# A change to a kernel

A Trainium2 kernel in raw Bass. Each change is traced through the code before it is run; then its result is given, and at the end why.

## The inputs

From the reference program:

~~~python
D_MODEL = 1024
BATCH = 1
SEQ = 256
DEPTH = 2
LRU_WIDTH = D_MODEL // 2
LRU_HEADS = 8
LRU_HEAD_DIM = LRU_WIDTH // LRU_HEADS
CONV_WIDTH = 4
LRU_C = 8.0
RWKV_WIDTH = D_MODEL // 2
RWKV_HEAD_DIM = 64
RWKV_HEADS = RWKV_WIDTH // RWKV_HEAD_DIM
DECAY_LORA = 64
AAA_LORA = 64
GATE_LORA = 128
RWKV_IN = 3 * RWKV_WIDTH + DECAY_LORA + AAA_LORA + GATE_LORA
EVEN_IN = 2 * LRU_WIDTH + RWKV_IN
GN_EPS = 64e-5
DIFF_HEAD_DIM = 64
DIFF_HEADS = D_MODEL // (2 * DIFF_HEAD_DIM)
DIFF_V_DIM = 2 * DIFF_HEAD_DIM
QKV_DIM = 2 * DIFF_HEADS * 2 * DIFF_HEAD_DIM + DIFF_HEADS * DIFF_V_DIM
ROPE_DIM = DIFF_HEAD_DIM // 4
ROPE_THETA = 500000.0
Q_BLOCK = 128
FFN_DIM = 2816
N_EXPERTS = 8
TOP_K = 2
EXPERT_DIM = 3584
RMS_EPS = 1e-6
F32 = jnp.float32
GRID_W = 64
CTX_LEN = 256
QBLK = 128
ROPE_THETA_2 = 10000.0
EPS = 1e-6
POOL_GROUPS = 4
POOL_CH = 64
POOL_DIM = POOL_GROUPS * POOL_CH
POOL_WINDOWS = (2, 4, 8, 16)
HEAD_DIM = 64
GQA_HEADS = 12
GQA_KV_HEADS = 4
MLA_HEADS = 8
MLA_V = 64
def setup_inputs(seed=0):
    out = dict(first_inputs(seed))
    for name, value in second_inputs(seed + 1).items():
        if name != "x":
            out[name + "_2"] = value
    return out
def setup_inputs(seed=0):
    import zlib
    import numpy as np
    out = dict(_drawn_inputs(seed))
    spreads = {}
    factors = {'e_gate_a_b': 8.0,
     'e_gate_x_b': 8.0,
     'e_k_k': 4.963,
     'e_k_a': 2.825,
     'e_gn_w': 3.714,
     'e_gn_b': 3.824,
     'o_k_norm': 3.162,
     'o_lambda_q1': 2.693,
     'o_subln': 3.998,
     'ctx_2': 3.295,
     'l0_ada_b_2': 4.057,
     'l0_norm_mix_2': 5.975,
     'l0_norm_ffn_2': 2.684,
     'l0_pool_scale_2': 5.824,
     'l0_q_gain_2': 8.0,
     'l0_k_gain_2': 8.0,
     'l1_ada_b_2': 4.533,
     'l1_norm_mix_2': 8.0,
     'l1_norm_ffn_2': 2.964,
     'l1_mla_q_a_gain_2': 8.0,
     'l1_mla_kv_a_gain_2': 8.0,
     'l1_mla_w_uq_2': 4.619,
     'l1_mla_q_gain_2': 8.0,
     'l1_mla_k_gain_2': 8.0,
     'l1_na_q_gain_2': 8.0,
     'l1_na_k_gain_2': 8.0,
     'l1_na_rpb_2': 40.765}
    for name, (base, spread) in spreads.items():
        noise = np.random.default_rng([zlib.crc32(name.encode()), seed]).standard_normal(out[name].shape)
        drawn = base * np.exp(spread * noise) if base else spread * noise
        out[name] = jnp.asarray(drawn.astype(out[name].dtype))
    for name, factor in factors.items():
        out[name] = (out[name] * factor).astype(out[name].dtype)
    return out
~~~

## The kernel

This version passes the check below. Parts that the changes do not touch are left out, as marked.

~~~python
import math
import numpy as np
import concourse.bass as bass
from concourse import mybir
from contextlib import ExitStack
P = 128
D = 1024
KD = D // P
T = 256
NT = T // P
F_FFN = 2816
N_EXP = 8
# ... lines 13 to 44 left out
N_STREAM = N_SLOTS_PADDED + N_EXP * NB_EXP
# ... lines 46 to 48 left out
CAP = P
MAX_VISITS = N_EXP + 3
# ... lines 51 to 77 left out
def program(nc, x_in, ctx_in, pos_in, pack_in, const_in, band_in, bias_in, stream_in, out):
# ... lines 79 to 85 left out
    MUL, ADD, SUB, MAX, MIN = ALU.mult, ALU.add, ALU.subtract, ALU.max, ALU.min
    ctx = ExitStack()
    with ctx:
# ... lines 89 to 103 left out
        with nc.sbuf_tensor("arena", [P, ARENA], f32) as arena:
# ... lines 105 to 108 left out
        r_mid = sb("r_mid", PARTS0 - LOW, f32r)
# ... lines 110 to 112 left out
        def sem(name):
            if name not in sems:
                sems[name] = ctx.enter_context(nc.semaphore(name))
            return sems[name]
# ... lines 117 to 148 left out
        counts = {}
        def step(eng, ins, name):
            ins.then_inc(sem(name), 1)
            counts[name] = counts.get(name, 0) + 1
            eng.wait_ge(sem(name), counts[name])
# ... lines 154 to 331 left out
        def down_pe(pe, f, at, i, first, last, marks=False):
# ... lines 333 to 336 left out
            for j in range(tiles):
                for hf in range(2):
# ... lines 339 to 341 left out
                    pe.matmul(dst, h_hi, hi, start=first, stop=False)
# ... lines 343 to 347 left out
        def blocks_pe(pe, f, ph, t0, b0, nb, spread, rest=None):
# ... lines 349 to 356 left out
            with pe.Fori(0, loops) as it:
# ... lines 358 to 366 left out
        def split_act(act, f, at, i, first=0, end=3):
            r, turn, blk = at
            if first == 0:
                act.wait_ge(f["ready"][r], turn * 16 + 16)
            for part in range(first, min(end, 2)):
# ... lines 372 to 385 left out
        def blocks_act(act, f, ph, t0, b0, nb):
# ... lines 387 to 395 left out
            with act.Fori(0, loops) as it:
# ... lines 397 to 400 left out
        def split_dve(dve, f, at, i, first=0, end=3):
            r, turn, blk = at
            for part in range(first, end):
# ... lines 404 to 422 left out
        def blocks_dve(dve, f, ph, t0, b0, nb, spread):
# ... lines 424 to 432 left out
            with dve.Fori(0, loops) as it:
# ... lines 434 to 465 left out
        def first_weights_pool(pool):
            split_dve(pool, swiglu, ffn_at("e_ffn", 0, 0), 0, 1, 2)
            pool.wait_ge(sem("pack_in"), 32)
            for v in range(N_EXP - 1, MAX_VISITS - 1):
                pool.dma_start(y_rows[v * P:(v + 1) * P, :], const[:, 0:D]).then_inc(sem("moe_rows_in"), 16)
# ... lines 471 to 507 left out
        def out_tile_pe(pe, n0, lhs, j, first, last):
            for hfs in ((0,), (1,)) if last else ((0, 1),):
                for k in range(KD):
                    n = n0 + k // 3
                    if first and k % 3 == 0:
# ... lines 513 to 799 left out
            def S(ins, name="dve_step"):
                step(dve, ins, name)
# ... lines 802 to 837 left out
            def S(ins, name="dve_step"):
                step(dve, ins, name)
# ... lines 840 to 866 left out
        def lru_gelu_pool(pool):
            def S(ins, name="pool_step"):
                step(pool, ins, name)
# ... lines 870 to 873 left out
            S(pool.tensor_tensor(gelu, gelu, g, MUL), "pool_out")
            pool.wait_ge(sem("lru_act"), 5)
            S(pool.tensor_tensor(y, y, gelu, MUL), "pool_out")
# ... lines 877 to 897 left out
        def lru_gelu_act(act):
            act.wait_ge(sem("pool_out"), 1)
# ... lines 900 to 912 left out
            def S(ins, name="dve_step"):
                step(dve, ins, name)
# ... lines 915 to 1162 left out
        def rwkv_act(act):
            for j in range(NT):
                act.wait_ge(sem("rw_tm"), j + 1)
                act.wait_ge(sem("pool_out"), 1)
# ... lines 1167 to 1186 left out
            def S(ins, name="dve_step"):
                step(dve, ins, name)
# ... lines 1189 to 1216 left out
            def S(ins, name="dve_step"):
                step(dve, ins, name)
# ... lines 1219 to 1244 left out
        def rwkv_out_pe(pe):
# ... lines 1246 to 1263 left out
            pe.wait_ge(sem("pool_out"), 2)
# ... lines 1265 to 1277 left out
            def S(ins, name="dve_step"):
                step(dve, ins, name)
# ... lines 1280 to 1406 left out
        def diff_cols_dve(dve):
            def S(ins, name="dve_step"):
                step(dve, ins, name)
# ... lines 1410 to 1416 left out
            c2 = float(np.float32(2.0 * math.pi - c1))
# ... lines 1418 to 1439 left out
            def S(ins, name="dve_step"):
                step(dve, ins, name)
# ... lines 1442 to 1585 left out
            for n in range(N_DU + 3):
                if n < N_DU:
                    scores(n)
                if n < ADA_1:
                    ada_pe(pe, 1, n, n + 1)
                if n == N_DU:
                    idle_pe(pe, 1, 6)
                if 0 <= n - 2 < N_DU:
                    turn(n - 2)
                if 0 <= n - 3 < N_DU:
                    values(n - 3)
            ada_pe(pe, 1, ADA_1, ADA_SLOTS)
            for j in range(NT):
                pe.wait_ge(sem("df_on"), j + 1)
                for c in range(8):
                    at = (c % 2) * T + j * P
                    ins = pe.transpose(psum[:, c // 2, at:at + P], dO[:, j, c * P:(c + 1) * P], ident)
            ins.then_inc(sem("mix_tr"), 1)
            ada_tr_pe(pe, 1)
            pe.wait_ge(sem("mix_fm"), 2)
            pe.wait_ge(sem("mix_fm_act"), 1)
            out_split_pe(pe, o_split, None, {(1, 1, BY_BANK): lambda: route_turn_pe(pe, 0), (1, 1, 6): lambda: route_logits_pe(pe, 0)})
        logit = sm("logit", 17)
        top = sm("top", 16)
        topf = sm("topf", 4)
        gts = sm("gts", 4)
        oneh = sm("oneh", 8)
        over, rank = sm("over", 8), sm("rank", 8)
        topi = sb("topi", 16, u32)
        plan_i = ar(9888, 16).bitcast(i32)
        plan_f = sm("plan_f", 16)
        xe = ar(6144, KD * CAP, "p (k s) -> p k s", k=KD)
        pick = parts(7168, NT * CAP, "p (j s) -> p j s", j=NT)
        giveT = parts(7680, NT * CAP, "p (j t) -> p j t", j=NT)
        row_parts = parts(2048, 4096, "p (k t) -> p k t", k=KD)
        oute_hi = parts(7936, D, "p (h n) -> p h n", h=2)
        oute_lo = [row_parts[:, 2 * h:2 * h + 2, 0:T] for h in range(2)]
        oute = ar(7936, D)
        gate_s, gate_next = sm("gate_s", 1), sm("gate_next", 1)
        NV = MAX_VISITS + 1
        tables = mat("gate_x")
        before = tables[:, 0:P]
        vsel, vpos, vwgt = [tables[:, P + 2 * NV * i:P + 2 * NV * (i + 1)] for i in range(3)]
        sel, pos, wgt = [t[:, 0:2 * N_EXP].rearrange("p (e j) -> p e j", j=NT) for t in (vsel, vpos, vwgt)]
        firsts = tables[:, 256:272].rearrange("p (j e) -> p j e", j=NT)
        gates, chosen = tables[:, 272:280], tables[:, 280:296]
        ss_rest, root_bias = sm("ss_rest", 1), sm("root_bias", 1)
# ... lines 1633 to 1639 stand in the diff
        back_i = ar(9912, 2 * NT).bitcast(i32)
        back_f = ar(9916, 2 * NT)
        back_at, back_ok, back_tmp = [ar(9920 + 2 * NV * i, 2 * NV) for i in range(3)]
        back_zero = ar(9008, 512)
        back_x = [ar(6144, D), oute]
        slot_x = ar(0, D)
        token_of = tables[:, 296:302].rearrange("p (j n) -> p j n", j=NT)
        slot_rstd, slot_index = ar(9908, 1), ar(9910, 1).bitcast(i32)
        PAIRS = NB_EXP // 2
        wp_hi, wp_lo = [parts(O_SPLIT + i * 4 * D, 4 * D, "p (q n) -> p q n", q=1) for i in range(2)]
        e_silu, e_h = [ar(10240 + 2 * CAP * i, 2 * CAP) for i in range(2)]
        eh_hi, eh_lo = [parts(10752 + 2 * CAP * i, 2 * CAP, "p (b t) -> p b t", b=2) for i in range(2)]
        tot = ar(9856, 8)
        which = ar(10144, 24, "p (n e) -> p n e", e=N_EXP)
        which_tmp = ar(10168, 48, "p (n e) -> p n e", e=N_EXP)
        CTX_AT = 3
        def chunks_at(p):
            return [2 * (p - GATHER_AT), 2 * (p - GATHER_AT) + 1] if 0 <= p - GATHER_AT < KD // 2 else []
        def ctx_parts_at(p):
            return [(p - CTX_AT, j) for j in range(NT)] if 0 <= p - CTX_AT < KD else []
        def steps_of(w, k, n=1):
            at = k * P
            if k < 6:
                return w[:, 0:3 * D].rearrange("p (m e) -> p m e", m=4)[:, :, at:at + n * P]
            return w[:, 3 * D:4 * D].rearrange("p (m e) -> p m e", m=4)[:, :, at - 6 * P:at + (n - 6) * P]
        def gate_up_of(r):
            return ring[:, r * SLOT:r * SLOT + 4 * D].rearrange("p (b e) -> p b e", b=2)
        def down_of(r):
            return ring[:, r * SLOT + 4 * D:(r + 2) * SLOT].rearrange("p (b e) -> p b e", b=2)
        def piece_of(r, q):
            if q < 4:
                return gate_up_of(r).rearrange("p b (g e) -> p (b g) e", g=2)[:, :, 2 * q * P:2 * (q + 1) * P]
            return down_of(r)[:, q - 4, :]
        gate_up = psum[:, 6, :].rearrange("p (b g n) -> p b g n", b=2, g=2)
        def moe_at(v, p):
            return 2 * (p % 2), v * G_EXP + p // 2, v * PAIRS + p
        def moe_more(eng):
            eng.wait_ge(sem("moe_plan"), 1)
            return eng.value_load(plan_i[0:1, 12:13], min_val=N_EXP - 1, max_val=MAX_VISITS - 1)
        def moe_count(eng):
            eng.wait_ge(sem("moe_plan"), 1)
            return eng.value_load(plan_i[0:1, 0:1], min_val=N_EXP, max_val=MAX_VISITS)
        def moe_pick_rows_pe(pe, dst, k):
            for j in range(NT):
                ins = pe.matmul(dst, xn[:, j, k * P:(k + 1) * P], pick[:, j, :].bitcast(f32), start=(j == 0), stop=(j == NT - 1))
            return ins
        def moe_gather_pe(pe, v):
            pe.wait_ge(sem("moe_pick"), v + 1)
            for half in range(2):
                for c in range(4):
                    k = 4 * half + c
                    ins = moe_pick_rows_pe(pe, psum[:, 4 + half, c * CAP:(c + 1) * CAP], k)
                ins.then_inc(sem("moe_gather"), 1)
        def moe_gate_up_pe(pe, at, first=False):
            r, turn, pair = at
            for k in range(KD):
                if first and k % 4 == 0:
                    pe.wait_ge(sem("moe_xe"), k // 4 + 1)
                if first and k == 0:
                    pe.wait_ge(sem("moe_w_lo"), 1)
                elif k == (2 if first else 0):
# ... lines 1701 to 1754 left out
        def route_tables_dve(dve):
            def S(ins, name="dve_step"):
                step(dve, ins, name)
            S(dve.tensor_scalar(before, cst("causal"), 0.0, None, ALU.is_lt))
            for dst in (vsel, vpos, vwgt):
                S(dve.memset(dst[:, 2 * N_EXP:2 * NV], 0.0))
            router = mat("router").rearrange("p (k e) -> p k e", k=KD)
            S(dve.tensor_tensor(router, router, vec("o_ln_ffn", 0, 8).unsqueeze(2).to_broadcast([P, KD, N_EXP]), MUL))
# ... lines 1763 to 1794 left out
        def route_choice_dve(dve, j):
            def S(ins, name="dve_step"):
                step(dve, ins, name)
            iota8 = cst("iota")[:, 0:N_EXP]
# ... lines 1799 to 1806 left out
        def route_dve(dve):
            def S(ins, name="dve_step"):
                step(dve, ins, name)
# ... lines 1810 to 1822 left out
            for j in range(NT):
                S(dve.tensor_scalar(token_of[:, j, 0:1], logit[:, 16:17], float(j * P), None, ADD))
# ... lines 1825 to 1834 left out
            S(dve.tensor_copy(pos.rearrange("p e j -> p j e"), psum[:, 7, 0:16].rearrange("p (j e) -> p j e", j=NT)))
            for j in range(NT):
                ins = dve.tensor_scalar(pick[:, j, :], cst("iota"), pos[:, 0, j:j + 1], sel[:, 0, j:j + 1], ALU.is_equal, MUL)
            ins.then_inc(sem("moe_pick"), 1)
            S(dve.tensor_scalar(over, psum[:, 7, 16:24], float(CAP), None, ALU.is_gt))
            S(dve.tensor_tensor_scan(rank, cst("ones")[:, 0:N_EXP], over, 0.0, MUL, ADD))
            for n, base in ((0, N_EXP), (12, N_EXP - 1)):
                S(dve.tensor_scalar(plan_f[:, n:n + 1], rank[:, 7:8], float(base), None, ADD))
                ins = dve.tensor_copy(plan_i[:, n:n + 1], plan_f[:, n:n + 1])
                if n:
                    ins.then_inc(sem("moe_plan"), 1)
                    dve.wait_ge(sem("moe_plan"), 1)
                else:
                    S(ins)
        def moe_pe(pe):
            pe.sem_inc(sem("moe_dn"), AHEAD)
            idle_pe(pe, 1)
            route_turn_pe(pe, 1)
            pe.wait_ge(sem("moe_choice"), 1)
            pe.matmul(psum[:, 7, 0:8], before, sel[:, :, 0], start=True, stop=True)
            pe.matmul(psum[:, 7, 8:24].rearrange("p (a e) -> p a e", a=2), cst("ones"),
                      sel[:, :, 0].unsqueeze(1).to_broadcast([P, 2, N_EXP]), start=True, stop=False)
            route_logits_pe(pe, 1)
            idle_pe(pe, 1, 5)
            pe.wait_ge(sem("moe_choice"), 2)
            pe.matmul(psum[:, 7, 8:16], before, sel[:, :, 1], start=False, stop=False)
            pe.matmul(psum[:, 7, 16:24], cst("ones"), sel[:, :, 1], start=False, stop=True).then_inc(sem("moe_routed"), 1)
            idle_pe(pe, 1, 6)
            pe.wait_ge(sem("norm_xn"), 5)
            moe_gather_pe(pe, 0)
            n_more = moe_more(pe)
            moe_gate_up_pe(pe, moe_at(0, 0), True)
            moe_transpose_pe(pe, moe_at(0, 0), 0)
            moe_gate_up_pe(pe, moe_at(0, 1))
            pe.wait_ge(sem("moe_tables"), 1)
            for j in range(NT):
                pe.matmul(psum[:, 0, 0:1], pick[:, j, :].bitcast(f32), token_of[:, j, 2:3],
                          start=(j == 0), stop=(j == NT - 1))
            def visit(v, more):
                for p in range(PAIRS):
                    if p > 0 and (p + 1 < PAIRS or more):
                        if p + 1 == PAIRS:
                            pe.wait_ge(sem("moe_xe"), v + 3)
                        moe_gate_up_pe(pe, moe_at(v, p + 1))
                    moe_down_pe(pe, moe_at(v, p), p)
                    if more and p + 1 == INDEX_AT:
                        pe.wait_ge(sem("moe_pick"), v + 2)
# ... lines 1882 to 1888 stand in the diff
                if more:
                    moe_transpose_pe(pe, moe_at(v, PAIRS), 0)
                    moe_gate_up_pe(pe, moe_at(v, PAIRS + 1))
                else:
                    l0_first_pe(pe)
                pe.wait_ge(sem("moe_out_act"), 2 * v + 2)
                if more:
                    return
                for j in range(NT):
                    for hf in range(2):
                        pe.matmul(psum[:, 2 * j + hf, :], giveT[:, j, :], oute_hi[:, hf, :], start=True, stop=False)
                pe.wait_ge(sem("moe_out_dve"), 1)
                for j in range(NT):
                    for hf in range(2):
                        ins = pe.matmul(psum[:, 2 * j + hf, :], giveT[:, j, :], oute_lo[hf], start=False, stop=True)
                    ins.then_inc(sem("moe_sum"), 1)
            with pe.Fori(0, n_more) as v:
                visit(v, True)
            visit(n_more, False)
        def moe_xe_act(act, half):
            ks = slice(4 * half, 4 * half + 4)
            act.wait_ge(sem("moe_xe_own"), half + 1)
            act.activation(xe_hi[:, ks, :], xe[:, ks, :], ACT.Copy).then_inc(sem("moe_xe_hi"), 1)
        def moe_split_act(act, at, p, first=0, end=6, free=True):
            r, turn, pair = at
            for q in range(first, end):
                src = piece_of(r, q)
                if q == 0:
                    act.wait_ge(e_ready[r], turn * 32 + 32)
                if q == 4:
                    act.wait_ge(e_ready[r + 1], turn * 32 + 32)
                if q < 4:
                    if free:
                        act.wait_ge(sem("moe_gu"), 4 * pair + (q - 3))
                    dst = steps_of(wp_hi[:, 0, :], 2 * q, 2)
                else:
                    act.wait_ge(sem("moe_dn"), 2 * pair + (q - 7 + AHEAD))
                    dst = d_hi[:, 2 * (p % 2) + q - 4, :]
                act.activation(dst, src, ACT.Copy).then_inc(sem("moe_w_hi"), 1)
        def moe_stage_act(act, at, nxt, p, chunks=(), ctx_parts=(), out=None, xe_next=False, between=None):
            if nxt is not None:
                moe_split_act(act, nxt, p + 1, 0, 3)
            act.wait_ge(sem("moe_gu"), 4 * at[2] + 4)
            act.activation(e_silu.rearrange("p (b n) -> p b n", b=2), gate_up[:, :, 0, :], ACT.Silu).then_inc(sem("moe_silu"), 1)
            if xe_next:
                act.activation(xe_hi, xe, ACT.Copy).then_inc(sem("moe_xe_hi"), 1)
            if nxt is not None:
# ... lines 1936 to 1944 left out
            for src, (c, j) in zip(spare, ctx_parts):
                act.activation(hT[:, c, T + j * P:T + j * P + P], src, ACT.Identity,
                               bias=mod[0][:, c, 1:2], scale=ge(0, 0, 1, c))
            act.activation(eh_hi, psum[:, 7, 0:2 * P].rearrange("p (b t) -> p b t", b=2), ACT.Copy)\
               .then_inc(sem("moe_h_hi"), 1)
            if nxt is not None:
                moe_split_act(act, nxt, p + 1, 5, 6)
        def moe_out_act(act, v, more):
            act.wait_ge(sem("moe_dn"), v * NB_EXP + (NB_EXP + AHEAD))
            for hf in range(2):
                dst = oute[:, hf * 512:(hf + 1) * 512] if more else oute_hi[:, hf, :]
                act.activation(dst, psum[:, 4 + hf, :], ACT.Copy, scale=gate_s)\
                   .then_inc(sem("moe_out_act"), 1)
        def moe_act(act):
            route_act(act)
            moe_split_act(act, moe_at(0, 0), 0, 1, 3, False)
            act.wait_ge(sem("moe_choice"), 3)
            act.activation(gates[:, 0:2], gts[:, 2:4], ACT.Sigmoid, scale=-1.0)
            act.activation(gates[:, 2:4], gts[:, 2:4], ACT.Sigmoid).then_inc(sem("small_act"), 1)
            act.activation(junk[:, 0:2], cst("freq")[:, 0:2], ACT.Silu)
            n_more = moe_more(act)
            moe_split_act(act, moe_at(0, 0), 0, 3, 4, False)
            for half in range(2):
                moe_xe_act(act, half)
                moe_split_act(act, moe_at(0, 0), 0, 4 + half, 5 + half, False)
            moe_stage_act(act, moe_at(0, 0), moe_at(0, 1), 0)
            def visit(v, more):
                for p in range(1, PAIRS):
                    moe_stage_act(act, moe_at(v, p), moe_at(v, p + 1) if more or p + 1 < PAIRS else None, p,
                                  chunks_at(p) if more else (), () if more else ctx_parts_at(p),
                                  xe_next=more and p + 1 == PAIRS,
                                  between=(lambda: l0_piece_act(act, 0)) if not more and p + 1 == PAIRS else None)
                    if not more and p == CTX_AT + KD:
                        act.activation(l0_x[1][0], hT[:, :, T:2 * T], ACT.Copy).then_inc(sem("l0_x_hi"), 1)
                if more:
                    moe_stage_act(act, moe_at(v, PAIRS), moe_at(v, PAIRS + 1), 0, out=v)
                else:
                    l0_piece_act(act, 1)
                    moe_out_act(act, v, False)
            with act.Fori(0, n_more) as v:
                visit(v, True)
            visit(n_more, False)
        def moe_pool(pool):
            pool.wait_ge(sem("norm_xn"), 5)
            pool.dma_start(x_rows.rearrange("(j p) d -> p j d", p=P), x_tm).then_inc(sem("moe_rows_in"), 16)
            moe_weights_pool(pool)
# ... lines 1991 to 2014 stand in the diff
                    pool.indirect_dma_start(back_x[j], None, y_rows,
                                            bass.IndirectOffsetOnAxis(back_i[:, 2 * n + j:2 * n + j + 1], 0))\
                        .then_inc(sem("moe_rows_in"), 16)
        def moe_back_pool(pool):
            def S(ins, name="pool_step"):
                step(pool, ins, name)
            S(pool.memset(back_zero[0:1, :], 0.0))
            for hf in range(2):
                pool.dma_start(y_rows[BACK_NONE:BACK_NONE + 1, hf * 512:(hf + 1) * 512], back_zero[0:1, :])                    .then_inc(sem("moe_rows_in"), 16)
            visits = cst("iota")[:, 0:NV].unsqueeze(2).to_broadcast([P, NV, NT])
            def by_visit(t):
                return t.rearrange("p (v j) -> p v j", j=NT)
            S(pool.tensor_scalar(by_visit(back_at), visits, float(P), -float(BACK_NONE), MUL, ADD))
            S(pool.tensor_tensor(back_at, back_at, vpos, ADD))
            S(pool.tensor_scalar(back_ok, vpos, 0.0, None, ALU.is_ge))
            S(pool.tensor_scalar(back_tmp, vpos, float(CAP), None, ALU.is_lt))
            S(pool.tensor_tensor(back_ok, back_ok, back_tmp, MUL))
            S(pool.tensor_scalar(by_visit(back_tmp), visits, plan_f[:, 12:13], None, ALU.is_lt))
            S(pool.tensor_tensor(back_ok, back_ok, back_tmp, MUL))
            S(pool.tensor_tensor(back_ok, back_ok, vsel, MUL))
            S(pool.tensor_tensor(back_at, back_at, back_ok, MUL))
# ... lines 2036 to 2049 stand in the diff
            return dve.tensor_scalar(token_of[:, j, 2:3], cst("ones")[:, 0:1], vwgt[:, visit_col(v, j)], None, MUL)
        def moe_pick_dve(dve, v, j):
            at = visit_col(v, j)
            ins = dve.tensor_scalar(pick[:, j, :], cst("iota"), vpos[:, at], vsel[:, at], ALU.is_equal, MUL)
            if j + 1 == NT:
                ins.then_inc(sem("moe_pick"), 1)
        def moe_xe_rows_dve(dve, half):
            ks = slice(4 * half, 4 * half + 4)
            dve.wait_ge(sem("moe_gather"), half + 1)
            gain = vec("o_ln_ffn", 4 * half, 4).unsqueeze(2).to_broadcast([P, 4, CAP])
            step(dve, dve.tensor_tensor(xe[:, ks, :], psum[:, 4 + half, :].rearrange("p (c s) -> p c s", c=4), gain, MUL),
                 "moe_xe_own")
        def moe_xe_lo_dve(dve, half):
            ks = slice(4 * half, 4 * half + 4)
            dve.wait_ge(sem("moe_xe_hi"), half + 1)
            dve.tensor_tensor(xe_lo[:, ks, :], xe[:, ks, :], xe_hi[:, ks, :].bitcast(f32), SUB).then_inc(sem("moe_xe"), 1)
        def moe_split_lo(eng, at, p, first=0, end=6):
            r, turn, pair = at
            for q in range(first, end):
                src = piece_of(r, q)
                hi, lo = [steps_of(w[:, 0, :], 2 * q, 2) if q < 4 else d[:, 2 * (p % 2) + q - 4, :]
                          for w, d in ((wp_hi, d_hi), (wp_lo, d_lo))]
                eng.wait_ge(sem("moe_w_hi"), 6 * pair + (q + 1))
                ins = eng.tensor_tensor(lo, src, hi.bitcast(f32), SUB)
                if q < 2:
                    ins.then_inc(sem("moe_w_lo"), 1)
                elif q in (3, 5):
                    ins.then_inc(e_used[r + q // 4], 1)
        def moe_stage_dve(dve, at, nxt, p, xe_next=None, more=True, gate=None):
            if nxt is not None:
                moe_split_lo(dve, nxt, p + 1, 0, 3)
            moe_hidden_dve(dve, at)
            if xe_next is not None:
                dve.wait_ge(sem("moe_xe_hi"), xe_next + 3)
                dve.tensor_tensor(xe_lo, xe, xe_hi.bitcast(f32), SUB).then_inc(sem("moe_xe"), 1)
            if nxt is not None:
                moe_split_lo(dve, nxt, p + 1, 3, 5)
            dve.wait_ge(sem("moe_h_hi"), at[2] + 1)
            if p in (1, 2) and not more:
                dve.tensor_copy(giveT[:, p - 1, :], psum[:, 7, 2 * P:3 * P])
            if p == 1:
                dve.tensor_copy(gate_s, gate)
            if p == INDEX_AT and more:
                dve.tensor_copy(gate_next, psum[:, 7, 2 * P + 2:2 * P + 3])
                dve.tensor_copy(slot_rstd, psum[:, 7, 2 * P + 1:2 * P + 2])
                dve.tensor_copy(slot_index, psum[:, 7, 2 * P:2 * P + 1]).then_inc(sem("moe_tables"), 1)
            moe_hidden_lo_dve(dve)
            if nxt is not None:
                moe_split_lo(dve, nxt, p + 1, 5, 6)
        def moe_out_dve(dve, v):
            for hf in range(2):
                dve.wait_ge(sem("moe_out_act"), 2 * v + (hf + 1))
                ins = dve.scalar_tensor_tensor(oute_lo[hf], psum[:, 4 + hf, :].rearrange("p (k t) -> p k t", k=2), gate_s,
                                               oute_hi[:, hf, :].bitcast(f32).rearrange("p (k t) -> p k t", k=2), MUL, SUB)
            ins.then_inc(sem("moe_out_dve"), 1)
        def moe_weights_pool(pool):
            def S(ins, name="pool_step"):
                step(pool, ins, name)
            first, second, gap = [gates[:, 2 * i:2 * i + 2] for i in range(3)]
            pool.wait_ge(sem("small_act"), 2)
            S(pool.tensor_tensor(gap, first, second, SUB))
            for j in range(NT):
                S(pool.tensor_scalar(wgt[:, :, j], firsts[:, j, :], gap[:, j:j + 1], None, MUL))
                S(pool.tensor_scalar(chosen[:, 8 * j:8 * j + 8], sel[:, :, j], second[:, j:j + 1], None, MUL))
                S(pool.tensor_tensor(wgt[:, :, j], wgt[:, :, j], chosen[:, 8 * j:8 * j + 8], ADD))
            S(pool.tensor_copy(token_of[:, :, 1], inv_rms[:, 0:2]))
            step(pool, pool.tensor_copy(token_of[:, :, 2], vwgt[:, 0:2]), "moe_tables")
        def moe_more_visits_pool(pool):
            def S(ins, name="pool_step"):
                step(pool, ins, name)
            iota8 = cst("iota")[:, 0:N_EXP]
            extra = MAX_VISITS - N_EXP
            pool.wait_ge(sem("moe_plan"), 1)
            S(pool.tensor_tensor(rank, rank, over, SUB))
            for n in range(extra):
                S(pool.tensor_scalar(which[:, n, :], rank, float(n), None, ALU.is_equal))
                S(pool.tensor_tensor(which[:, n, :], which[:, n, :], over, MUL))
                S(pool.tensor_tensor(which_tmp[:, 0, :], which[:, n, :], iota8, MUL))
                for e in (4, 2, 1):
                    S(pool.tensor_tensor(which_tmp[:, 0, 0:e], which_tmp[:, 0, 0:e], which_tmp[:, 0, e:2 * e], ADD))
                S(pool.tensor_copy(plan_f[:, 9 + n:10 + n], which_tmp[:, 0, 0:1]))
            S(pool.tensor_copy(plan_f[:, 1:9], iota8))
            pool.tensor_copy(plan_i[:, 1:12], plan_f[:, 1:12]).then_inc(sem("moe_plan"), 1)
            pool.wait_ge(sem("moe_plan"), 2)
        def moe_more_values_pool(pool):
            def S(ins, name="pool_step"):
                step(pool, ins, name)
            extra = MAX_VISITS - N_EXP
            for dst, src in ((vsel, sel), (vpos, pos), (vwgt, wgt)):
                for n in range(extra):
                    own = which_tmp[:, 0:NT, :]
                    S(pool.tensor_tensor(own, which[:, n, :].unsqueeze(1).to_broadcast([P, NT, N_EXP]),
                                         src.rearrange("p e j -> p j e"), MUL))
# ... lines 2143 to 2149 stand in the diff
            moe_xe_rows_dve(dve, 0)
            moe_xe_rows_dve(dve, 1)
            moe_xe_lo_dve(dve, 0)
            moe_split_lo(dve, own, 0, 3, 4)
            moe_xe_lo_dve(dve, 1)
            moe_split_lo(dve, nxt, 1, 0, 2)
            moe_hidden_dve(dve, own)
            moe_split_lo(dve, nxt, 1, 2, 4)
            dve.wait_ge(sem("moe_h_hi"), 1)
            moe_hidden_lo_dve(dve)
            moe_split_lo(dve, nxt, 1, 4, 6)
        def moe_hidden_dve(dve, at):
            dve.wait_ge(sem("moe_silu"), at[2] + 1)
            dve.tensor_tensor(e_h.rearrange("p (b n) -> p b n", b=2), e_silu.rearrange("p (b n) -> p b n", b=2),
                              gate_up[:, :, 1, :], MUL).then_inc(sem("moe_h32"), 1)
        def moe_hidden_lo_dve(dve):
            dve.tensor_tensor(eh_lo, psum[:, 7, 0:2 * P].rearrange("p (b t) -> p b t", b=2), eh_hi.bitcast(f32), SUB)\
               .then_inc(sem("moe_h"), 1)
        def moe_back_dve(dve, v, i):
            n, j, hf = i // 4, i // 2 % 2, i % 2
            if i % 4 == 0:
                dve.wait_ge(sem("moe_rows_in"), v * 32 + (BACK0 + 32 * n + 32))
            cols = slice(hf * 512, (hf + 1) * 512)
            ins = dve.tensor_tensor(x_tm[:, j, cols], x_tm[:, j, cols], back_x[j][:, cols], ADD)
            if i == 3:
                ins.then_inc(sem("ctx_xn"), 1)
        def moe_dve(dve):
            route_dve(dve)
            moe_first_dve(dve)
            def visit(v, more, first=False):
                for p in range(1, PAIRS):
                    if not more and p + 1 == PAIRS:
                        l0_lo_dve(dve, 1, slice(0, KD), 1)
                    moe_stage_dve(dve, moe_at(v, p), moe_at(v, p + 1) if more or p + 1 < PAIRS else None, p,
                                  xe_next=v if more and p + 1 == PAIRS else None, more=more,
                                  gate=psum[:, 0, 0:1] if first else gate_next)
                    if p == 1 and not more:
                        for j in range(NT):
                            ins = dve.tensor_scalar(xn[:, j, :], xc_tm[:, j, :], ctx_rstd[:, j:j + 1], None, MUL)
                        ins.then_inc(sem("ctx_xn"), 1)
                    if more and p in (3, 4):
                        moe_gate_dve(dve, v + 1, p - 3)
                        moe_pick_dve(dve, v + 1, p - 3)
                    if not more and p in BACK_AT:
# ... lines 2194 to 2199 stand in the diff
                    moe_stage_dve(dve, moe_at(v, PAIRS), moe_at(v, PAIRS + 1), 0)
                else:
                    l0_piece_dve(dve, 0)
                    l0_piece_dve(dve, 1)
                    moe_out_dve(dve, v)
            visit(0, True, True)
            n_more = moe_more(dve)
            with dve.Fori(1, n_more) as v:
                visit(v, True)
            visit(n_more, False)
            for j in range(NT):
                dve.wait_ge(sem("moe_sum"), j + 1)
                step(dve, dve.tensor_tensor(x_tm[:, j, :], x_tm[:, j, :],
                                            psum[:, 2 * j:2 * j + 2, :].rearrange("p b n -> p (b n)"), ADD), "moe_x")
            dve.wait_ge(sem("x_squares"), 4 * NT)
        def spread_diag_dve(dve, layer, idx, cond, diag):
            d3 = diag.rearrange("p (c n) -> p c n", c=8)
            for c in range(8):
                ins = dve.tensor_scalar(d3[:, c, :], ident, mod[layer][:, 8 * idx + c, cond:cond + 1], None, MUL)
            step(dve, ins, "spread_diag")
        def spread_out_dve(dve, q, dst, bank=6):
            dve.wait_ge(sem("spread_ps"), q + 1)
            step(dve, dve.tensor_copy(dst, psum[:, bank:bank + 2, :].rearrange("p b n -> p (b n)")), "spread_ev")
        def spread_dve(dve, q, layer, idx, cond, dst, diag, bank=6):
            spread_diag_dve(dve, layer, idx, cond, diag)
            spread_out_dve(dve, q, dst, bank)
        def spread_pe(pe, q, diag, bank=6):
            pe.wait_ge(sem("spread_diag"), q + 1)
            for b in range(2):
                ins = pe.matmul(psum[:, bank + b, :], cst("ones"), diag[:, 512 * b:512 * b + 512], start=True, stop=True)
            ins.then_inc(sem("spread_ps"), 1)
        at_mx, at_rs, at_rc = sm("at_mx", 4), sm("at_rs", 4), sm("at_rc", 4)
        at_n = {"pe": 0, "act": 0, "dve": 0}
        def attn_slots(n):
            return range(n + 3)
        def attn_pe(pe, units, probs, pT, between={}):
            u0 = at_n["pe"]
            at_n["pe"] += len(units)
            def scores(n):
                un, b = units[n], 2 * (n % 2)
                if n >= 2:
                    pe.wait_ge(sem("at_exp"), u0 + n - 1)
                for i in range(2):
                    ins = pe.matmul(psum[:, b + i, 0:un["keys"]], un["q"][i], un["k"][i], start=True, stop=True)
                ins.then_inc(sem("at_s"), 1)
            def turn(n):
# ... lines 2246 to 2311 left out
            def S(ins, name="dve_step"):
                step(dve, ins, name)
# ... lines 2314 to 2595 left out
            def S(ins, name="dve_step"):
                step(dve, ins, name)
# ... lines 2598 to 2614 left out
            def S(ins, name="dve_step"):
                step(dve, ins, name)
# ... lines 2617 to 2980 left out
            def S(ins):
                ins.then_inc(sem("route_x"), 1)
                done[0] += 1
                pool.wait_ge(sem("route_x"), done[0])
# ... lines 2985 to 3185 left out
            def S(ins, name="dve_step"):
                step(dve, ins, name)
# ... lines 3188 to 3195 left out
            def S(ins, name="dve_step"):
                step(dve, ins, name)
# ... lines 3198 to 3268 left out
        def _(sp):
# ... lines 3270 to 3280 left out
            with sp.Fori(1, min(G_MOE, g_end)) as g:
# ... lines 3282 to 3295 left out
            with sp.Fori(1, (N_EXP - 1) * G_EXP) as g:
# ... lines 3297 to 3303 left out
            with sp.Fori(N_EXP - 1, n_visits) as v:
                expert = sp.value_load(plan_i[0:1, bass.ds(v + 1, 1)], min_val=0, max_val=N_EXP - 1)
                with sp.Fori(0, G_EXP) as g:
# ... lines 3307 to 3316 left out
            with sp.Fori(G_MOE + 1, g0) as g:
# ... lines 3318 to 3323 left out
            with sp.Fori(g0 + 2, g_end) as g:
# ... lines 3325 to 3364 left out
        def _(act):
# ... lines 3366 to 3395 left out
            act.wait_ge(sem("pool_out"), 2)
# ... lines 3397 to 3473 left out
def packed(i):
# ... lines 3475 to 3488 left out
    mats = {**gate, "w2a2": np.concatenate([i["e_w2"][0], i["e_a2"][0]], 0), "g2": i["e_g2"][0],
            "router": i["o_router"][0].reshape(KD, P, N_EXP).transpose(1, 0, 2), "pool_w": pool}
# ... lines 3491 to 3497 left out
def stream(i):
# ... lines 3499 to 3529 left out
    for e in range(N_EXP):
# ... lines 3531 to 3574 left out
~~~

## The check

Each version is built for the chip and then run in the instruction-level simulator with its race detector on. The run must end, and the outputs must be finite and agree with the reference within bounds. A version can fail by a data race, a semaphore race, a deadlock, NaN or inf, wrong values, a read of memory that it has not written, or a refusal by the build. The simulator fills memory that was never written with NaN and refuses most reads of bytes that still belong to an earlier tile.

## Change 1, to the kernel above

~~~diff
--- before.py
+++ after.py
@@ -1633,7 +1633,7 @@
         xe_hi, xe_lo = [parts(27648 + D * i, D, "p (k s) -> p k s", k=KD) for i in range(2)]
         AHEAD, POOL_LRU = 4, 3
         INDEX_AT, GATHER_AT = 6, 8
-        BACK_AT, BACK0 = (3, 4, 5, 6, 9, 10, 11, 12), 96
+        BACK_AT, BACK0 = (4, 5, 6, 7, 10, 11, 12, 13), 96
         x_rows = nc.dram_tensor("x_rows", (NT * P, D), f32).ap()
         BACK_NONE = (MAX_VISITS - 1) * P
         y_rows = nc.dram_tensor("y_rows", (BACK_NONE + 1, D), f32).ap()
@@ -1882,7 +1882,7 @@
                     if more and p + 1 == GATHER_AT:
                         pe.wait_ge(sem("pool_out"), POOL_LRU + v + 1)
                     if not more and p + 1 == CTX_AT:
-                        pe.wait_ge(sem("ctx_xn"), 2)
+                        pe.wait_ge(sem("ctx_xn"), 3)
                     if p + 1 < PAIRS:
                         moe_transpose_pe(pe, moe_at(v, p + 1), p + 1, chunks_at(p + 1) if more else (),
                                          () if more else ctx_parts_at(p + 1), more)
@@ -1991,24 +1991,29 @@
             moe_split_lo(pool, moe_at(0, 0), 0, 4, 6)
             moe_more_visits_pool(pool)
             moe_more_values_pool(pool)
-            moe_back_pool(pool)
             n_more = moe_more(pool)
-            pool.wait_ge(sem("moe_rows_in"), BACK0)
-            with pool.Fori(0, n_more) as v:
+            pool.wait_ge(sem("moe_rows_in"), BACK0 - 32)
+            def visit(v, first=False):
                 pool.wait_ge(sem("moe_tables"), v + 2)
                 pool.sem_inc(sem("pool_step"), 1)
                 pool.indirect_dma_start(slot_x, None, x_rows, bass.IndirectOffsetOnAxis(slot_index, 0))\
                     .then_inc(sem("moe_rows_in"), 16)
-                pool.wait_ge(sem("moe_rows_in"), v * 32 + (BACK0 + 16))
+                pool.wait_ge(sem("moe_rows_in"), BACK0 - 16 if first else v * 32 + (BACK0 + 16))
                 pool.sem_inc(sem("pool_step"), 1)
                 pool.tensor_scalar(slot_x, slot_x, slot_rstd, None, MUL).then_inc(sem("pool_out"), 1)
+                if first:
+                    counts["pool_step"] += 2
+                    moe_back_pool(pool)
                 pool.wait_ge(sem("moe_out_act"), 2 * v + 2)
                 pool.sem_inc(sem("pool_step"), 1)
                 pool.dma_start(y_rows[bass.ds(v * P, P), :], oute).then_inc(sem("moe_rows_in"), 16)
+            visit(0, True)
+            with pool.Fori(1, n_more) as v:
+                visit(v)
             pool.wait_ge(sem("moe_rows_in"), n_more * 32 + BACK0)
             pool.sem_inc(sem("pool_step"), 1)
             for n in range(2):
-                pool.wait_ge(sem("ctx_xn"), (2, 6)[n])
+                pool.wait_ge(sem("ctx_xn"), (3, 7)[n])
                 if n == 0:
                     moe_back_index_pool(pool)
                 for j in range(NT):
@@ -2036,14 +2041,14 @@
             S(pool.tensor_tensor(back_tmp[:, 0:12], back_at[:, 0:12], back_at[:, 12:24], ADD))
             S(pool.tensor_tensor(back_tmp[:, 0:6], back_tmp[:, 0:6], back_tmp[:, 6:12], ADD))
             S(pool.tensor_tensor(back_tmp[:, 0:2], back_tmp[:, 0:2], back_tmp[:, 2:4], ADD))
-            step(pool, pool.tensor_tensor(back_tmp[:, 0:2], back_tmp[:, 0:2], back_tmp[:, 4:6], ADD), "pool_out")
+            step(pool, pool.tensor_tensor(back_tmp[:, 0:2], back_tmp[:, 0:2], back_tmp[:, 4:6], ADD), "ctx_xn")
         def moe_back_index_pool(pool):
             pool.tensor_tensor(back_f[:, 2:4], back_tmp[:, 0:2], back_f[:, 0:2], SUB).then_inc(sem("ctx_xn"), 1)
-            pool.wait_ge(sem("ctx_xn"), 3)
+            pool.wait_ge(sem("ctx_xn"), 4)
             pool.tensor_scalar(back_f, back_f, float(BACK_NONE), None, ADD).then_inc(sem("ctx_xn"), 1)
-            pool.wait_ge(sem("ctx_xn"), 4)
+            pool.wait_ge(sem("ctx_xn"), 5)
             pool.tensor_copy(back_i, back_f).then_inc(sem("ctx_xn"), 1)
-            pool.wait_ge(sem("ctx_xn"), 5)
+            pool.wait_ge(sem("ctx_xn"), 6)
         def visit_col(v, j):
             return bass.ds(v * NT + j, 1) if not isinstance(v, int) else slice(v * NT + j, v * NT + j + 1)
         def moe_gate_dve(dve, v, j):
@@ -2143,7 +2148,8 @@
                     for e in (4, 2):
                         S(pool.tensor_tensor(own[:, :, 0:e], own[:, :, 0:e], own[:, :, e:2 * e], ADD))
                     S(pool.tensor_tensor(dst[:, 2 * (N_EXP + n):2 * (N_EXP + n) + NT], own[:, :, 0], own[:, :, 1], ADD))
-            S(pool.tensor_scalar(vpos[:, 2 * N_EXP:2 * MAX_VISITS], vpos[:, 2 * N_EXP:2 * MAX_VISITS], -float(CAP), None, ADD))
+            step(pool, pool.tensor_scalar(vpos[:, 2 * N_EXP:2 * MAX_VISITS], vpos[:, 2 * N_EXP:2 * MAX_VISITS], -float(CAP),
+                                          None, ADD), "pool_out")
         def moe_first_dve(dve):
             own, nxt = moe_at(0, 0), moe_at(0, 1)
             moe_split_lo(dve, own, 0, 1, 3)
@@ -2194,6 +2200,7 @@
                         moe_back_dve(dve, v, BACK_AT.index(p))
                     if first and p == PAIRS - 1:
                         dve.wait_ge(sem("pool_out"), POOL_LRU)
+                        dve.wait_ge(sem("ctx_xn"), 1)
                         dve.tensor_reduce(back_f[:, 0:NT], back_at.rearrange("p (v j) -> p j v", j=NT), AX.X, MIN)\
                            .then_inc(sem("ctx_xn"), 1)
                 if more:
~~~

### Trace

1. The hunks in order.
   - `BACK_AT` moves from (3,4,5,6,9,10,11,12) to (4,5,6,7,10,11,12,13).
   - The PE wait on `ctx_xn` goes from 2 to 3.
   - Pool: `moe_back_pool` moves from before the loop into a peeled visit 0. The `moe_rows_in` waits become BACK0-32 and BACK0-16, `counts["pool_step"]` gains 2, the Fori starts at 1, and the `ctx_xn` waits become (3, 7).
   - The last step of `moe_back_pool` increments `ctx_xn` instead of `pool_out`. The waits in `moe_back_index_pool` become 4, 5, 6.
   - The last step of `moe_more_values_pool` increments `pool_out`.
   - DVE adds `wait_ge(sem("ctx_xn"), 1)` before the reduction of `back_at`.

2. `pool_out`. The LRU steps give 1 and 2. The final `vpos` step now gives 3, and `step` waits for counts = 3. The peeled visit's `tensor_scalar` gives 4. PE waits `POOL_LRU + v + 1`, which is 4 for v=0, 5 for v=1 and 3+n_more for the last trip. Could DVE read the extra columns of `vpos`, `vsel` or `vwgt` too early? They start at visit 8, first picked in visit 7, and DVE has passed `pool_out` >= 3 in visit 0. All three tables are complete at that increment, so this holds.

3. `ctx_xn`. Pool's last step gives 1. DVE waits 1, its `tensor_reduce` gives 2, and the `xn` write at p=1 of the last visit gives 3. PE waits 3 at p+1=3. Pool waits 3, and its three index operations give 4, 5 and 6, each waited. DVE's i=3 addition gives 7, and pool waits 7. Can an index increment stand in for the `xn` one? No: the first of them is issued only after 3. The printed increments form one ordered chain.

4. `moe_rows_in`. Three initial DMAs give 48 and the `x_rows` DMA gives 64, which is BACK0-32. The visit-0 gather gives 80, which is BACK0-16. `moe_back_pool` adds two DMAs for 112, and the visit-0 `y_rows` write gives 128. Visit 1's gather gives 144, and its wait is 32+112=144. With n_more=7 the loop ends at 96+224=320, the value waited after it. Each wait asks for the full total issued, so no DMA's partial increments can fill in for another's. The Trainium skill's DMA page says only the full increment means that the data landed, and these waits respect that.

5. Destinations of the DMAs now in flight together. `y_rows[BACK_NONE]` is row 1280; visit 0 writes rows 0 to 127. The source `back_zero` is 9008..9519, while `oute` is 7936..8959 and `slot_x` is 0..1023. These are disjoint. Other users of 9008..9519 during visit 0 are in left-out lines.

6. `pool_step`. Before `moe_back_pool` in the peeled visit, two `sem_inc` have run and counts is raised by 2. The memset therefore brings the semaphore exactly to its waited count, and the later steps follow. The third `sem_inc` comes after all of them.

7. Could the moved pool block deadlock? Pool waits `moe_tables` >= 2, given by DVE at p=6 of visit 0, before DVE reaches its new wait at p=13. `moe_back_pool` needs only pool-written tables and `plan_f[:, 12:13]`, covered by `moe_plan`. DVE's wait at p=13 is met before pool needs `moe_out_act` >= 2. There is no cycle.

8. `BACK_AT` in the last visit. NB_EXP is 3584/128=28, so PAIRS=14 and p runs 1..13. At p=4, i=0 waits 32*n_more+128, which pool's first two return gathers supply after `ctx_xn` 3. At p=7, i=3 releases pool. At p=10, i=4 waits 32*n_more+160, supplied by the second pair. The counts and order hold here.

9. The last index is now p=13. With i=7, j=1, hf=1, the DVE reads `back_x[j][:, cols]`, that is `oute[:, 512:1024]`, arena columns 8448..8959. `oute` is `ar(7936, D)` and `oute_hi` is `parts(7936, D, ...)`. Do they share bytes? The `arena` block is closed before `r_mid` is allocated, and ACT selects `oute` or `oute_hi` as alternate destinations of one stage. The same offset points to an overlay, although the bodies of `ar` and `parts` are left out.

10. Who writes those bytes next? In the last visit `moe_out_act` waits `moe_dn` >= `v * NB_EXP + (NB_EXP + AHEAD)` and writes `oute_hi[:, hf, :]`. The final `moe_dn` follows from PE's last down products, which need `eh_lo` of p=13, signalled by `moe_h` in `moe_hidden_lo_dve`.

11. With i=7 formerly at p=12, DVE order was: addition at p=12, stage p=13, `moe_h`. The read preceded the signal in the chain `moe_h` -> PE -> `moe_dn` -> ACT, which covered the overwrite. DVE is a strict FIFO by the Trainium skill's tensor engine page.

12. Now the order is `moe_stage_dve(p=13)`, with `moe_h` inside it, and only then `moe_back_dve(..., 7)`. The chain to ACT starts before the read. Is anything else in between? ACT runs `l0_piece_act(act, 1)` and then `moe_out_act`; neither printed line waits for DVE's addition. The addition has no increment of its own at i=7. DVE's next work is `l0_piece_dve(0)` and `(1)`. An order would exist only if `l0_piece_act(1)` waited on something derived from those; its body is left out. The analogous expert split on ACT waits only `e_ready`, `moe_gu` and `moe_dn`, none of which follows the addition on DVE.

13. The i=6 addition at p=12 reads columns 0..511 and still precedes the final `moe_h`, so the hf=0 write is ordered. Only the hf=1 half is exposed: DVE reading 8448..8959 against ACT writing them. In time DVE will usually win, because PE still has down products to do, but nothing printed orders the pair.

14. Weighing. The semaphore renumbering, the peeled visit and the DMA totals close. The remaining fault is the last back addition, moved behind the final `moe_h`, against ACT's overlaid `oute_hi` write. A happens-before detector would report it whatever the timing. The forecast is a data race on the second half of `oute`/`oute_hi`. The doubt is a possible wait in the left-out `l0_piece_act`, or the left-out address mapping.

Verdict before the run: it fails with a data race (chance of passing: 36 in 100).

### Result

The version failed with a data race.

~~~text
RaceCondition: Single-core race (core 0)
WRITE(r_mid) without proper synchronization with prior op READ(arena) which is DVE instruction #1694, but this WRITE is only synchronized with DVE instructions through #1693.
Prior Instruction I-17107 : DVE TensorTensor out=[dt.float32@x_set+1536:[[2048, 128], [1, 512]]] in=[dt.float32@x_set+1536:[[2048, 128], [1, 512]], dt.float32@arena_set+8448:[[29805, 128], [1, 512]]] op=AluOpType.add 
Current Instruction I-13305 : ACT Activation out=[dt.float32r@r_mid_set+2304:[[4096, 128], [1, 512]]] in=[dt.float32@psum_set+2560:[[4096, 128], [1, 512]], 0, dt.float32@small_set+563:[[768, 128], [1, 1]], 0] func=ActivationFunctionType.Copy  update:S[moe_out_act]++1
~~~

## Trying a fix

Steps 9 to 12 found it. DVE #1694 is the i=7 addition at p=13, reading `arena_set+8448`; ACT's `r_mid_set+2304` write is the hf=1 half of `oute_hi`. Synchronization through #1693 stops just short of the read. The last `BACK_AT` entry must precede the final `moe_h`.

~~~diff
--- before.py
+++ after.py
@@ -1634,5 +1634,5 @@
         AHEAD, POOL_LRU = 4, 3
         INDEX_AT, GATHER_AT = 6, 8
-        BACK_AT, BACK0 = (4, 5, 6, 7, 10, 11, 12, 13), 96
+        BACK_AT, BACK0 = (4, 5, 6, 7, 9, 10, 11, 12), 96
         x_rows = nc.dram_tensor("x_rows", (NT * P, D), f32).ap()
         BACK_NONE = (MAX_VISITS - 1) * P
~~~

With i=7 at p=12, its read of `oute` precedes the p=13 `moe_h`, so the chain through PE and `moe_dn` orders ACT's write. The second four additions stand where the passing kernel had them; the first four keep the change's later places. At p=9 DVE waits for gathers released by i=3 at p=7, so no cycle forms and no count changes. The remaining risk is a hidden fault around the peeled visit or in left-out lines. Chance of passing: 89 in 100.

The patched version passed the check.

The run confirms that the patched version passes the check; it was not run on a chip. The patch cures the fault by placing the read before the signal. It gives up the later places of i=4 to i=7 and leaves two trips, not three, between i=3 and i=4. "must precede the final `moe_h`" is too strong: a wait in `moe_out_act` on an increment added at i=7 would also order the pair.

## Why change 1 failed

The write by ACT must be ordered after the read by DVE of the same bytes, as the check's message requires. Before the change the i=7 addition stood at p=12, ahead of the p=13 `moe_h`, and `moe_out_act` waits on the `moe_dn` that follows that signal.

On a chip the engines are ordered only by semaphores, as the Trainium skill's architecture page says, so the hazard is real. DVE needs no further wait for i=7, while PE's down products and ACT's first half still stand before the write. Whether wrong data would ever appear is not run.

The trace in hindsight. The forecast was right, and by the real cause. Steps 11 and 12 decided it, and step 13 rightly limited the fault to the hf=1 half. Step 9 inferred the overlay of `oute` and `oute_hi` without the bodies of `ar` and `parts`, and step 12 left the omitted `l0_piece_act` open. The message settles both: the bytes overlap, and no wait on ACT covers the addition. Step 7 is wrong in one clause: the tables that `moe_back_pool` reads are not only pool-written, since `pos` is a view of `vpos` and DVE writes it in `route_dve`. That write comes before DVE's `moe_plan` increment, for which pool has waited, so the step's finding of no deadlock stands. Step 5 left other users of 9008..9519 open; the patched version, which keeps that placement, drew no complaint from the check. No second fault showed.

To carry over. When a read is moved in a loop whose stages signal another engine, check whether it still precedes the last signal in the chain that releases its buffer, including overlays under another tensor name. If it does not, some other wait must order the next write to those bytes after the read.
